# A change to a kernel

A Trainium2 kernel in Tile. Each change is traced through the code before it is run; then its result is given, and at the end why.

## The inputs

From the reference program:

~~~python
D_MODEL = 1024
BATCH = 1
SEQ = 512
DEPTH = 1
DEC_BATCH = 8
DEC_SEQ = 16
PAST_LEN = 256
CHUNK = 64
SB_HEADS = 6
SB_DIM = 64
SB_WIDTH = SB_HEADS * SB_DIM
SB_BLOCK = 128
POOL_WINDOWS = (2, 4, 8, 16)
POOL_GROUPS = 4
POOL_GDIM = 64
POOL_WIDTH = POOL_GROUPS * POOL_GDIM
POOL_HIST = max(POOL_WINDOWS) - 1
GLA_HEADS = 4
GLA_DK = 96
GLA_DV = 96
GLA_KW = GLA_HEADS * GLA_DK
GLA_VW = GLA_HEADS * GLA_DV
GLA_RANK = 16
GLA_TAU = 16.0
N_BRANCH = 3
MEM_LEN = 256
X_HEADS = 4
X_DIM = D_MODEL // X_HEADS
FF = -(-8 * D_MODEL // (3 * 256)) * 256
EPS = 1e-6
IN_SPLITS = (SB_WIDTH, SB_WIDTH, SB_WIDTH, POOL_WIDTH, GLA_KW, GLA_KW, GLA_VW, GLA_VW, GLA_RANK, D_MODEL, D_MODEL, D_MODEL)
IN_WIDTH = 3 * SB_WIDTH + POOL_WIDTH + 2 * GLA_KW + 2 * GLA_VW + GLA_RANK + N_BRANCH * D_MODEL
kernel_name = 'stickbreak_pool_gla_hybrid_stream_step'
~~~

The reference program's inputs, by name, type and shape:

~~~text
x_prompt: float32 [1, 512, 1024]
x_sample: float32 [8, 16, 1024]
mem_prompt: float32 [1, 256, 1024]
cache_sb_k: float32 [1, 8, 256, 6, 64]
cache_sb_v: float32 [1, 8, 256, 6, 64]
state_pool: float32 [1, 8, 15, 256]
state_gla: float32 [1, 8, 4, 96, 96]
cache_mem_k: float32 [1, 8, 256, 4, 256]
cache_mem_v: float32 [1, 8, 256, 4, 256]
w_in: float32 [1, 1024, 6032]
w_gla_a2: float32 [1, 16, 384]
b_gla_a: float32 [1, 384]
gla_norm: float32 [1, 384]
w_pool: float32 [1, 4, 64, 64]
pool_scale: float32 [1, 256]
w_branch_a: float32 [1, 384, 1024]
w_branch_b: float32 [1, 256, 1024]
w_branch_c: float32 [1, 384, 1024]
w_mix_out: float32 [1, 1024, 1024]
mem_norm: float32 [1, 1024]
w_xq: float32 [1, 1024, 1024]
w_xk: float32 [1, 1024, 1024]
w_xv: float32 [1, 1024, 1024]
w_xo: float32 [1, 1024, 1024]
w_ffn_in: float32 [1, 1024, 5632]
w_ffn_out: float32 [1, 2816, 1024]
norm_mix_pre: float32 [1, 1024]
norm_mix_post: float32 [1, 1024]
norm_x_pre: float32 [1, 1024]
norm_x_post: float32 [1, 1024]
norm_ffn_pre: float32 [1, 1024]
norm_ffn_post: float32 [1, 1024]
~~~

## The kernel

This version passes the check below. Parts that the changes do not touch are left out, as marked.

~~~python
from contextlib import ExitStack
import concourse.bass as bass
import concourse.tile as tile
from concourse import bass_utils, mybir
from concourse.masks import make_identity
from concourse._compat import with_exitstack
F32 = mybir.dt.float32
F32R = mybir.dt.float32r
BF16 = mybir.dt.bfloat16
U32 = mybir.dt.uint32
AF = mybir.ActivationFunctionType
ALU = mybir.AluOpType
AX = mybir.AxisListType
P = 128
D = 1024
KT = 8
NT = 5
TOK = 640
HALF = 320
PARTS = ((0, 384), (384, 256))
NB = 8
EPS = 1e-6
SBW = 384
GW = 384
FF = 2816
# ... lines 26 to 37 left out
):
# ... lines 39 to 49 left out
    va = sbp.tile([P, NT, SBW], F32, name="va")
    p0 = open_pool("p0", "right")
    nc.scalar.preload_act_table_set("natural_log_exp_and_others")
    def bank(shape, tag="z", name="ps"):
        bufs = {"g": 2, "t": 2, "z": 2, "o": 2}[tag]
        return psum.tile(shape, F32, tag=tag, bufs=bufs, name=name)
# ... lines 56 to 80 left out
    def load_w8(w2d, cols, name, eng=None):
        return [load_w(w2d, 0, 4, cols, name + "a", eng), load_w(w2d, 4, 4, cols, name + "b", eng)]
    def load_w512(w2d, c0, cw, name):
        return [load_w(w2d, 2 * j, 2, [(c0, cw)], f"{name}{j}") for j in range(4)]
    def products(ps, todo, late, mid=None):
# ... lines 86 to 94 left out
    def gemm_nat(ps, xh, xl, t0, slots, c0, cw, late=None, mid=None):
        todo = []
        for wh, wl, k0, nk in slots:
            for kk in range(nk):
                k = k0 + kk
                ah, al = xh[:, k, t0:t0 + P], xl[:, k, t0:t0 + P]
                bh, bl = wh[:, kk, c0:c0 + cw], wl[:, kk, c0:c0 + cw]
                todo.append(((ah, bh), (ah, bl), (al, bh)))
        products(ps, todo, late, mid)
    def gemm_T(ps, slots, c0, xh, xl, t0, n, late=None):
# ... lines 105 to 112 left out
    def split(h, l, src):
        nc.scalar.copy(h, src)
        nc.vector.tensor_tensor(l, src, h.bitcast(F32), ALU.subtract)
# ... lines 116 to 132 left out
        nc.scalar.activation(junk, src, AF.Square, accum_out=ss)
        return rstd_of(ss, 1, D)
    def gain_tile(pool, g, tag, bufs=1):
# ... lines 136 to 148 left out
        for b, tp in enumerate(tps):
            split(dst_h[:, 4 * b:4 * b + 4, t0:t0 + P], dst_l[:, 4 * b:4 * b + 4, t0:t0 + P], tp)
    def normed(wpool, src, gain, bufs=2, xn=None):
# ... lines 152 to 163 left out
    def norm_T(wpool, src, gain, dst_h, dst_l, t0, bufs=2):
# ... lines 165 to 167 left out
    ident = const.tile([P, P], F32, name="ident")
# ... lines 169 to 178 left out
    hT_h = hpool.tile([P, KT, TOK], F32R, tag="th", name="hT_h")
    hT_l = hpool.tile([P, KT, TOK], F32R, tag="tl", name="hT_l")
    w_in2 = w_in[0]
    widths = [276] * 5 + [278] * 2
    def load_nat(c, raw=False):
        p0_, p1_ = sum(widths[:c]), sum(widths[:c + 1])
        cols, o = [], 0
        for w0_, wn in ((768, 384), (1408, 768), (2944, 16), (2176, 768)):
            lo, hi = max(o, p0_), min(o + wn, p1_)
            if lo < hi:
                cols.append((w0_ + lo - o, hi - lo))
# ... lines 190 to 192 left out
        return load_w8(w_in2, cols, f"n{c}")
    xts = [p0.tile([P, D], F32, tag="xt", bufs=3, name="xt") for i in range(NT)]
# ... lines 195 to 199 left out
    for i in range(2, NT):
# ... lines 201 to 205 left out
    for i in range(NT):
        xn = p0.tile([P, D], F32, tag="xn", bufs=3, name="xn")
# ... lines 208 to 233 left out
    seg = tmpc.tile([P, NB, 16], F32, name="seg")
    nc.gpsimd.memset(seg, 1.0)
    sel(seg, [[-16, NB], [0, 16]], 0, 1)
    sel(seg, [[16, NB], [0, 16]], 15, -1)
# ... lines 238 to 244 left out
    bmask = const.tile([P, NB], F32, name="bmask")
    nc.vector.tensor_copy(bmask, seg[:, :, 0])
    tmpc.release()
    gmask = const.tile([P, 2, NB], F32, name="gmask")
    nc.gpsimd.memset(gmask, 1.0)
    sel(gmask, [[128, 2], [-32, NB]], 0, 1)
    sel(gmask, [[-128, 2], [32, NB]], 31, -1)
# ... lines 252 to 271 left out
    qk_nat = natc.tile([P, NT, 2 * GW], F32, name="qk_nat")
    vg_nat = natc.tile([P, NT, 2 * GW], F32, name="vg_nat")
    lr_nat = natc.tile([P, NT, 16], F32, name="lr_nat")
    oa_h = oab.tile([P, 3, TOK], F32R, name="oa_h")
    oa_l = oab.tile([P, 3, TOK], F32R, name="oa_l")
# ... lines 277 to 285 left out
    for g, w in enumerate((2, 4, 8, 16)):
        f, r = g // 2, (g % 2) * 64
        nc.gpsimd.memset(rc[r:r + 64, f, :], 1.0 / w)
        for p_ in range(w - 1):
            nc.gpsimd.memset(rc[r:r + 64, f, p_:p_ + 1], 1.0 / (p_ + 1))
    w_in2 = w_in[0]
    regions = ((0, 384, va), (384, 1152, qk_nat), (1152, 1168, lr_nat), (1168, 1936, vg_nat))
    def nat_unit(c, ws, i, late=None):
        p0_, p1_ = sum(widths[:c]), sum(widths[:c + 1])
        ps = bank([P, p1_ - p0_], "g", "ps_n")
        gemm_nat(ps, hT_h, hT_l, i * P, ws, 0, p1_ - p0_, late)
        for r0, r1, dst in regions:
            lo, hi = max(r0, p0_), min(r1, p1_)
            if lo < hi:
                nc.scalar.copy(dst[:, i, lo - r0:hi - r0], ps[:, lo - p0_:hi - p0_])
    def proj_nat(c):
        ws = load_nat(c)
        for i in range(NT):
            nat_unit(c, ws, i)
    for c, i in ((0, 0), (0, 1), (1, 0), (1, 1), (0, 2), (1, 2), (0, 3), (1, 3), (0, 4), (1, 4)):
        nat_unit(c, (w_n0, w_n1)[c], i, 1 if i < 2 else None)
    U_p = poolw.tile([P, 2, 527], F32, name="U_p")
    U_s = poolw.tile([P, 2, NB, 31], F32, name="U_s")
    usc = poolw.tile([P, 2, P], F32, name="usc")
    nc.gpsimd.memset(U_p[:, :, 0:15], 0.0)
    hist = poolw.tile([NB * 15, 256], F32, name="hist")
    nc.sync.dma_start(hist, state_pool[0].rearrange("b j c -> (b j) c"))
    for f in range(2):
        tp = bank([P, P], "t", "tp_h")
        nc.tensor.transpose(tp[:, 0:120], hist[:, f * P:(f + 1) * P], ident[:120, :120])
        nc.vector.tensor_copy(U_s[:, f, :, 0:15], tp[:, 0:120].rearrange("p (b j) -> p b j", j=15))
    ws = load_w8(w_in2, [(1152, 256)], "u")
    for f in range(2):
        for half in range(2):
            ps = bank([P, HALF], "g", "ps_u")
            gemm_T(ps, ws, f * P, hT_h, hT_l, half * HALF, HALF)
            if half == 0:
                nc.scalar.copy(U_p[:, f, 15:335], ps)
            else:
                nc.scalar.copy(U_p[:, f, 335:527], ps[:, 0:192])
                nc.scalar.copy(usc[:, f, :], ps[:, 192:320])
# ... lines 327 to 329 left out
    A_s = poolw.tile([P, 2, NB, 31], F32, name="A_s")
    B_s = poolw.tile([P, 2, NB, 31], F32, name="B_s")
# ... lines 332 to 363 left out
    for t_i in range(2):
        un = poolw.tile([P, 256], F32, tag="un", bufs=2, name="un")
        tp = bank([P, 256], "t", "tp_u")
        for f in range(2):
            src = U_p[:, f, 399:527] if t_i == 0 else usc[:, f, :]
            nc.tensor.transpose(tp[:, f * P:(f + 1) * P], src, ident)
# ... lines 370 to 372 left out
        else:
            for b in range(NB):
                nc.sync.dma_start(pool_s[0, b], un[16 * b + 1:16 * b + 16, :])
    for c in range(3):
        ws = load_w8(w_in2, [(c * 256, 256)], f"qk{c}")
        for f in range(2):
            ft = 2 * c + f
            for half in range(2):
                ps = bank([P, HALF], "g", "ps_qk")
                gemm_T(ps, ws, f * P, hT_h, hT_l, half * HALF, HALF)
                dst = qkT[:, ft, half * HALF:(half + 1) * HALF]
                if ft < 3:
                    nc.scalar.mul(dst, ps, 0.125)
                else:
                    nc.any.tensor_copy(dst, ps)
    for i in range(NT):
        tp = bank([P, SBW], "t", "tp_k")
        for p_ in range(3):
            nc.tensor.transpose(tp[:, p_ * P:(p_ + 1) * P], qkT[:, 3 + p_, i * P:(i + 1) * P], ident)
        kst = poolw.tile([P, SBW], F32, tag="kst", bufs=2, name="kst")
        nc.any.tensor_copy(kst, tp)
        if i < 4:
            nc.sync.dma_start(sbk_p[0, 0, i * P:(i + 1) * P].rearrange("t h d -> t (h d)"), kst)
            nc.sync.dma_start(sbv_p[0, 0, i * P:(i + 1) * P].rearrange("t h d -> t (h d)"), va[:, i, :])
        else:
            nc.sync.dma_start(sbk_s[0].rearrange("b t h d -> (b t) (h d)"), kst)
            nc.sync.dma_start(sbv_s[0].rearrange("b t h d -> (b t) (h d)"), va[:, i, :])
    poolw.release()
    sbw = open_pool("sbw", "right")
    def softplus(z, n):
        t = sbw.tile([P, 512], F32, tag="t", bufs=3, name="sp")[:, 0:n]
# ... lines 404 to 408 left out
    def stick(z, t, m, n):
        w = sbw.tile([P, 512], F32, tag="w", bufs=3, name="w")[:, 0:m * n]
# ... lines 411 to 416 left out
    wTs, oacc = {}, {}
# ... lines 418 to 423 left out
    class PromptUnit:
        def __init__(self, i, ev, od):
            self.i, self.n, self.hs = i, (i + 1) * P, (ev, od)
        def scores(self):
            i, n = self.i, self.n
            m = len(self.hs[0])
            zs = [bank([P, 512], "z", "z")[:, 0:m * n] for _ in range(2)]
            for j in range(m):
                for r in range(2):
                    p_, rs = self.hs[r][j] // 2, slice(64 * r, 64 * r + 64)
                    nc.tensor.matmul(zs[r][:, j * n:(j + 1) * n], qkT[rs, p_, i * P:(i + 1) * P],
                                     qkT[rs, 3 + p_, 0:n], start=True, stop=True)
            self.w = []
            for z in zs:
# ... lines 438 to 440 left out
                mask_diag(w, i, m, n)
                self.w.append(w)
        def turn(self):
            for r, w in enumerate(self.w):
                hs = self.hs[r]
                tp = bank([P, 512], "t", "tp_w")
                for k in range(len(hs) * (self.i + 1)):
                    nc.tensor.transpose(tp[:, k * P:(k + 1) * P], w[:, k * P:(k + 1) * P], ident)
                wT = sbw.tile([P, 512], F32, tag="wT", bufs=2, name="wT")
                if r:
                    nc.scalar.copy(wT[:, 0:len(hs) * self.n], tp[:, 0:len(hs) * self.n])
                else:
                    nc.vector.tensor_copy(wT[:, 0:len(hs) * self.n], tp[:, 0:len(hs) * self.n])
                for j, h in enumerate(hs):
# ... lines 455 to 480 stand in the diff
            for half in range(2):
                tp = bank([P, 2, 2, P], "t", "tp_kc")
                for j in range(2):
                    for t_ in range(2):
                        nc.tensor.transpose(tp[:, j, t_, :], self.kn[:, 2 * half + j, t_, :], ident)
                if half:
                    nc.scalar.copy(kt[:, 2:4, 0:256], tp.rearrange("p j t k -> p j (t k)"))
                else:
                    nc.vector.tensor_copy(kt[:, 0:2, 0:256], tp.rearrange("p j t k -> p j (t k)"))
            nc.gpsimd.tensor_copy(kt[:, :, 256:272],
                                  qkT[:, 3 + p_, 512 + 64 * g:576 + 64 * g].rearrange("p (j q) -> p j q", q=16))
            self.bdq = bdq = sbw.tile([P, 4, 32], F32, tag="bdq", bufs=2, name="bdq")
            nc.gpsimd.memset(bdq, 0.0)
            for r in range(2):
                rs = slice(64 * r, 64 * r + 64)
# ... lines 496 to 502 stand in the diff
            t = softplus(z, 272)
            nc.vector.tensor_tensor(t[:, 256:272], t[:, 256:272], smask, ALU.mult)
            self.w = w = stick(z, t, 1, 272)
            nc.vector.copy_predicated(w[:, 256:272], invm.bitcast(U32), zero16)
            self.we = we = sbw.tile([P, NB, 16], F32, tag="we", bufs=2, name="we")
            nc.vector.tensor_tensor(we, w[:, None, 256:272].broadcast_to([P, NB, 16]),
                                    gmask[:, self.g, :, None].broadcast_to([P, NB, 16]), ALU.mult)
        def turn(self):
            tp = bank([P, 3, P], "t", "tp_ws")
            for k in range(2):
                nc.tensor.transpose(tp[:, k, :], self.w[:, k * P:(k + 1) * P], ident)
            nc.tensor.transpose(tp[:, 2, :], self.we.rearrange("p b k -> p (b k)"), ident)
            self.wT = sbw.tile([P, 3, P], F32, tag="wT", bufs=2, name="wTs")
            nc.vector.tensor_copy(self.wT, tp)
        def out(self):
            po = bank([P, P], "g", "pos")
            nc.tensor.matmul(po, self.wT[:, 2, :], va[:, 4, self.p_ * P:(self.p_ + 1) * P], start=True, stop=False)
            for k in range(2):
                for j in range(4):
                    js = slice(32 * j, 32 * j + 32)
                    nc.tensor.matmul(po[js, :], self.wT[:, k, js], self.vn[:, j, k, :], start=False, stop=(k == 1))
            self.on = sbw.tile([P, P], F32, tag="on", bufs=1, name="on")
            nc.scalar.copy(self.on, po)
        def back(self):
            po = bank([P, P], "g", "tp_on")
            nc.tensor.transpose(po, self.on, ident)
            pv = po.rearrange("p (j r q) -> p j r q", r=2, q=16)
            for r in range(2):
                rs = slice(64 * r, 64 * r + 64)
                cs = slice(512 + 64 * self.g, 576 + 64 * self.g)
                split(oa_h[rs, self.p_, cs].rearrange("p (j q) -> p j q", q=16),
                      oa_l[rs, self.p_, cs].rearrange("p (j q) -> p j q", q=16), pv[rs, :, r, :])
    invm = const.tile([P, 16], F32, name="invm")
    nc.vector.tensor_scalar(invm, smask, -1.0, 1.0, ALU.mult, ALU.add)
    zero16 = const.tile([P, 16], F32, name="zero16")
    nc.gpsimd.memset(zero16, 0.0)
# ... lines 539 to 561 stand in the diff
                    ws[c] = load_nat(c)
# ... lines 563 to 575 stand in the diff
    mrg = mrgp.tile([P, KT, TOK], F32, name="mrg")
    brp = open_pool("brp", "right")
    glw = open_pool("glw", "right")
    S = None
    def gla_prep(i):
        sample = i == 4
        qT = glw.tile([96, 4, P], F32, tag="qT", bufs=2, name="qT")
        kT = glw.tile([96, 4, P], F32, tag="kT", bufs=2, name="kT")
        tp = bank([96, 4, P], "t", "tp_q")
        for h in range(4):
            nc.tensor.transpose(tp[:, h, :], qk_nat[:, i, h * 96:(h + 1) * 96], ident)
        nc.scalar.mul(qT, tp, 96 ** -0.5)
        tp = bank([96, 4, P], "t", "tp_k")
        for h in range(4):
            nc.tensor.transpose(tp[:, h, :], qk_nat[:, i, GW + h * 96:GW + (h + 1) * 96], ident)
        nc.scalar.copy(kT, tp)
        tp = bank([16, P], "t", "tp_lr")
        nc.tensor.transpose(tp, lr_nat[:, i, :], ident)
        lrT = glw.tile([17, P], F32, tag="lrT", name="lrT")
        nc.gpsimd.memset(lrT, 1.0)
        nc.scalar.copy(lrT[0:16, :], tp)
# ... lines 597 to 608 left out
        nc.scalar.copy(bT, pb)
        E = glw.tile([96, 4, P], F32, tag="E", bufs=2, name="E")
# ... lines 611 to 616 left out
        eL = glw.tile([96, 4, NB], F32, tag="eL", bufs=2, name="eL")
# ... lines 618 to 621 left out
        nc.vector.tensor_tensor(E, E, qT, ALU.mult)
        return qT, kT, bT, E, eL
    def gla_main(i, pre, S):
        sample = i == 4
        levels = (8, 4, 2, 1) if sample else (64, 32, 16, 8, 4, 2, 1)
        qT, kT, bT, E, eL = pre
# ... lines 628 to 632 left out
        for h in range(4):
            nc.tensor.matmul(pa[:, h, :], kT[:, h, :], qT[:, h, :], start=True, stop=True)
        nc.vector.tensor_tensor(attT, pa, ident[:, None, :].broadcast_to([P, 4, P]), ALU.mult)
        for hh in levels:
            nb = 64 // hh
            nk = P - hh
            X = glw.tile([96, 4, P], F32, tag="X", bufs=2, name="X")
            def vw(t):
                return t.rearrange("p h (n two c) -> p (h n) two c", two=2, c=hh)
            bv, xv, kv, qv = vw(bT), vw(X), vw(kT), vw(qT)
            ref = bv[:, :, 0, hh - 1:hh].broadcast_to([96, 4 * nb, hh])
            if hh == 1:
                nc.vector.tensor_tensor(xv[:, :, 1, :], bv[:, :, 1, :], ref, ALU.subtract)
                nc.scalar.activation(xv[:, :, 1, :], xv[:, :, 1, :], AF.Exp, scale=1.0 / TAU)
                nc.gpsimd.tensor_copy(xv[:, :, 0, :], kv[:, :, 0, :])
            else:
                nc.vector.tensor_tensor(xv[:, :, 0, :], ref, bv[:, :, 0, :], ALU.subtract)
                nc.vector.tensor_tensor(xv[:, :, 1, :], bv[:, :, 1, :], ref, ALU.subtract)
                nc.scalar.activation(X, X, AF.Exp, scale=1.0 / TAU)
                nc.vector.tensor_tensor(xv[:, :, 0, :], xv[:, :, 0, :], kv[:, :, 0, :], ALU.mult)
            nc.vector.tensor_tensor(xv[:, :, 1, :], xv[:, :, 1, :], qv[:, :, 1, :], ALU.mult)
# ... lines 654 to 660 left out
        po = bank([P, 4, 96], "o", "po_g")
        if sample:
            for h in range(4):
                hs = slice(h * 96, (h + 1) * 96)
                nc.tensor.matmul(po[:, h, :], attT[:, h, :], v[:, hs], start=True, stop=False)
                qp = glw.tile([96, NB, 32], F32, tag="X", bufs=2, name="qp")
# ... lines 667 to 671 left out
                for q in range(2):
                    bs = slice(4 * q, 4 * q + 4)
                    st = glw.tile([96, 4, 96], F32, tag="st", bufs=1, name="st")
                    nc.sync.dma_start(st, state_gla[0, bs, h].rearrange("b k v -> k b v"))
                    for b in range(4 * q, 4 * q + 4):
                        j = b // 2
                        nc.tensor.matmul(po[32 * j:32 * j + 32, h, :], qp[:, b, :], st[:, b - 4 * q, :],
                                         start=False, stop=(b % 2 == 1))
                    ve = glw.tile([P, 4, 96], F32, tag="X", bufs=2, name="ve")
                    nc.vector.tensor_tensor(ve, v[:, None, hs].broadcast_to([P, 4, 96]),
                                            bmask[:, bs, None].broadcast_to([P, 4, 96]), ALU.mult)
                    pk = bank([96, 4, 96], "o", "pk")
                    nc.tensor.matmul(pk, kd[:, hs], ve, start=True, stop=True)
                    for b in range(4):
                        nc.vector.scalar_tensor_tensor(st[:, b, :], st[:, b, :], eL[:, h, 4 * q + b:4 * q + b + 1],
                                                       pk[:, b, :], ALU.mult, ALU.add)
                    nc.sync.dma_start(gla_s[0, bs, h].rearrange("b k v -> k b v"), st)
            S_new = None
        else:
            for h in range(4):
                hs = slice(h * 96, (h + 1) * 96)
                nc.tensor.matmul(po[:, h, :], attT[:, h, :], v[:, hs], start=True, stop=(S is None))
                if S is not None:
                    nc.tensor.matmul(po[:, h, :], E[:, h, :], S[:, h, :], start=False, stop=True)
            pk = bank([96, 4, 96], "o", "pk")
            for h in range(4):
                hs = slice(h * 96, (h + 1) * 96)
                nc.tensor.matmul(pk[:, h, :], kd[:, hs], v[:, hs], start=True, stop=True)
# ... lines 700 to 707 left out
                nc.sync.dma_start(gla_p[0, 0].rearrange("h k v -> k h v"), S_new)
        nc.scalar.activation(sg, gc, AF.Exp, scale=-1.0)
        nc.vector.tensor_scalar(sg, sg, 2.0 ** 63, None, ALU.min)
        nc.scalar.activation(sg, sg, AF.Ln, bias=1.0)
        nc.scalar.activation(sg, sg, AF.Exp, scale=-1.0)
        nc.vector.tensor_tensor(sg, sg, gc, ALU.mult)
        nc.vector.tensor_tensor(sg, sg, gn, ALU.mult)
        sq = glw.tile([P, GW], F32, tag="la", name="sq")
        nc.scalar.activation(sq, po, AF.Square)
        ss = stat.tile([P, 4], F32, tag="ss4", name="ss4")
        nc.vector.tensor_reduce(ss, sq.rearrange("p (h d) -> p h d", h=4), AX.X, ALU.add)
        r = rstd_of(ss, 4, 96)
        nc.vector.tensor_tensor(gc.rearrange("p (h d) -> p h d", h=4), po,
                                r[:, :, None].broadcast_to([P, 4, 96]), ALU.mult)
        nc.vector.tensor_tensor(gc, gc, sg, ALU.mult)
# ... lines 723 to 730 stand in the diff
            gla_main(i, pre, None)
        else:
            S = gla_main(i, pre, S)
        pre = nxt
    glw.release()
    def branch(g0, w_b, kx, oh, ol, pool, name, mode, mh=None, ml=None):
        for c in range(4):
            wg = load_w8(w_in2, [(g0 + c * 256, 256)], f"g{name}{c}")
            wb = [load_w(w_b, 0, kx, [(c * 256, 256)], f"b{name}{c}")]
            for f in range(2):
                ft = 2 * c + f
                for half in range(2):
                    sl = slice(half * HALF, (half + 1) * HALF)
                    ps = bank([P, HALF], "g", "ps_g")
# ... lines 745 to 758 left out
                    if mode == "last":
                        split(mh[:, ft, sl], ml[:, ft, sl], m)
    branch(2960, w_branch_a[0], 3, oa_h, oa_l, brp, "a", "first")
# ... lines 762 to 765 left out
    for i in range(NT):
        tp = bank([P, 3, P], "t", "tp_oc")
        for p_ in range(3):
            nc.tensor.transpose(tp[:, p_, :], vg_nat[:, i, GW + p_ * P:GW + (p_ + 1) * P], ident)
        split(oc_h[:, :, i * P:(i + 1) * P], oc_l[:, :, i * P:(i + 1) * P], tp)
# ... lines 771 to 773 left out
    mT_h = mpool.tile([P, KT, TOK], F32R, name="mT_h")
    mT_l = mpool.tile([P, KT, TOK], F32R, name="mT_l")
# ... lines 776 to 780 left out
    X = resid.tile([P, NT, D], F32, name="X")
    ypool = open_pool("ypool", "right")
    Y = ypool.tile([P, NT, D], F32, name="Y")
    for i in range(NT):
        nc.sync.dma_start(X[:, i, :], x_rows(i))
    class ProjD:
        def __init__(self, w2d, xh, xl, Y, wpool, gain, name):
            self.w2d, self.xh, self.xl, self.Y, self.wpool, self.gain, self.name = w2d, xh, xl, Y, wpool, gain, name
            self.ssp = stat.tile([P, NT, 2], F32, tag="ssp", bufs=2, name="ssp")
            self.ws = load_w512(w2d, 0, 512, name + "0")
        def unit(self, i, c, mid=None):
            ps = bank([P, 512], "g", "ps_d")
            gemm_nat(ps, self.xh, self.xl, i * P, self.ws, 0, 512, None, mid)
            junk = self.wpool.tile([P, 512], F32, tag="junk", bufs=1, name="junk")
            nc.scalar.activation(junk, ps, AF.Square, accum_out=self.ssp[:, i, c:c + 1])
            cs = slice(c * 512, (c + 1) * 512)
            nc.vector.tensor_tensor(self.Y[:, i, cs], ps, self.gain[:, cs], ALU.mult)
        def start(self, i):
            self.unit(i, 0)
        def finish(self, wpool, gain2, done, order=tuple(range(NT)), in_y=False):
            self.ws = load_w512(self.w2d, 512, 512, self.name + "1")
            res = self.Y if in_y else X
            xns = {}
            for j, i in enumerate(order):
                self.unit(i, 1, (lambda: done(order[j - 2], xns[order[j - 2]])) if j > 1 else None)
                ss = stat.tile([P, 1], F32, tag="ss", name="ss")
                nc.vector.tensor_reduce(ss, self.ssp[:, i, :], AX.X, ALU.add)
                r = rstd_of(ss, 1, D)
                for cs in (slice(0, 512), slice(512, D)):
# ... lines 810 to 816 left out
    xT_h = hpool.tile([P, KT, TOK], F32R, tag="th", name="xT_h")
    xT_l = hpool.tile([P, KT, TOK], F32R, tag="tl", name="xT_l")
# ... lines 819 to 821 left out
    for i in range(NT):
# ... lines 823 to 826 left out
    qT = xap.tile([P, KT, 656], F32, name="qT")
    mkT = xap.tile([P, KT, 256], F32, name="mkT")
    mv = xap.tile([P, 2, D], F32, name="mv")
    nc.gpsimd.memset(qT[:, :, 640:656], 0.0)
    def proj_q():
        chunks = {}
        def load(c):
            chunks[c] = load_w8(w_xq[0], [(c * 256, 256)], f"xq{c}")
        def unit(c, f, part):
            t0, n = PARTS[part]
            ps = bank([P, n], "g", "ps_xq")
            gemm_T(ps, chunks[c], f * P, xT_h, xT_l, t0, n, 1 if c < 2 else None)
            nc.scalar.mul(qT[:, 2 * c + f, t0:t0 + n], ps, 1.0 / 16.0)
        for c in range(2):
            load(c)
        for part in range(2):
            for c in range(2):
                for f in range(2):
                    unit(c, f, part)
# ... lines 846 to 850 left out
        for c in range(2, 4):
            load(c)
            if c == 3:
                mem = mem_norm_T()
            for f in range(2):
                for part in range(2):
                    unit(c, f, part)
        return mem
    def mem_norm_T():
        mkp = open_pool("mkp", "right")
        memT_h = mkp.tile([P, KT, 256], F32R, name="memT_h")
        memT_l = mkp.tile([P, KT, 256], F32R, name="memT_l")
        mw = open_pool("mw", "right")
        gm = gain_tile(mw, mem_norm, "gm")
        for i in range(2):
            xt = mw.tile([P, D], F32, tag="xt", bufs=1, name="mt")
            nc.sync.dma_start(xt, mem_prompt[0, i * P:(i + 1) * P, :])
            norm_T(mw, xt, gm, memT_h, memT_l, i * P)
        mw.release()
        return mkp, memT_h, memT_l
    xw = open_pool("xw")
    mkp, memT_h, memT_l = proj_q()
    xsw = open_pool("xsw", "right")
    oT_h = hpool.tile([P, KT, TOK], F32R, tag="th", name="oT_h")
    oT_l = hpool.tile([P, KT, TOK], F32R, tag="tl", name="oT_l")
    def softmax(ps, n):
        mx = stat.tile([P, n], F32, tag=f"mx{n}", name="mx")
        nc.vector.tensor_reduce(mx, ps, AX.X, ALU.max)
        nc.vector.tensor_scalar(mx, mx, -1.0, None, ALU.mult)
        pr = xw.tile([P, 2, 256], F32, tag="pr", bufs=2, name="pr")
        sm = stat.tile([P, n], F32, tag=f"sm{n}", name="sm")
        for j in range(n):
            nc.scalar.activation(pr[:, j, :], ps[:, j, :], AF.Exp, bias=mx[:, j:j + 1],
                                 accum_out=sm[:, j:j + 1])
        nc.vector.reciprocal(sm, sm)
# ... lines 886 to 957 stand in the diff
            for dk in range(2):
                k = 4 * hp + 2 * j + dk
                nc.tensor.matmul(ps[:, j, :], qT[:, k, i * P:(i + 1) * P], mkT[:, k, :],
                                 start=(dk == 0), stop=(dk == 1))
        return softmax(ps, 2)
    def xp_out(i, hp, pr):
        tp = bank([P, 2, 2, P], "t", "tp_p")
        for j in range(2):
            for m in range(2):
                nc.tensor.transpose(tp[:, j, m, :], pr[:, j, m * P:(m + 1) * P], ident)
        pT = xw.tile([P, 2, 2, P], F32, tag="pT", bufs=2, name="pT")
        nc.any.tensor_copy(pT, tp)
        po = bank([P, 4, P], "o", "xo")
        for j in range(2):
            for dk in range(2):
                for m in range(2):
                    c0 = (2 * hp + j) * 256 + dk * P
# ... lines 975 to 991 stand in the diff
    Y = ypool.tile([P, NT, D], F32, name="Y2")
    nw = open_pool("nw2", "right")
    g1 = gain_tile(nw, norm_x_post, "g1")
    g2 = gain_tile(nw, norm_ffn_pre, "g2")
    xo = ProjD(w_xo[0], oT_h, oT_l, Y, nw, g1, "xo")
    pend = None
    ready = [4]
    for u in range(8):
        pr = xp_score(u // 2, u % 2)
        if u % 2 and ready:
            xo.start(ready.pop())
        if pend:
            xp_out(*pend)
            if pend[1]:
                ready.append(pend[0])
        pend = (u // 2, u % 2, pr)
    xp_out(*pend)
# ... lines 1009 to 1014 left out
    fT_h = fpool.tile([P, KT, TOK], F32R, name="fT_h")
    fT_l = fpool.tile([P, KT, TOK], F32R, name="fT_l")
    xd = tc.dram_tile([NT, P, D], F32, name="xd")
# ... lines 1018 to 1024 left out
    def after_xo(i, xn):
        for b, tp in enumerate(transposed(xn)):
            ks = slice(4 * b, 4 * b + 4)
            nc.scalar.copy(x32(i)[:, ks, :], tp)
            src = tp.rearrange("p k (two c) -> p k two c", two=2) if i == 4 else tp
            split(cols(fT_h[:, ks], i), cols(fT_l[:, ks], i), src)
# ... lines 1031 to 1035 left out
    Y = X
# ... lines 1037 to 1044 left out
    def s_prep(a, b, o):
# ... lines 1046 to 1050 left out
        split(S_h[:, 0:8, o:o + w], S_l[:, 0:8, o:o + w], b)
        split(S_h[:, 8:16, o:o + w], S_l[:, 8:16, o:o + w], a)
    def gt(k):
        return [(t[:, k, 0:512], t[:, k, 512:TOK]) for t in (ga_h, ga_l)]
    def g_split(k, s):
        (ph_, sh_), (pl_, sl_) = gt(k)
        two = lambda t: t.rearrange("p (t c) -> p t c", t=2)
        split(two(ph_), two(pl_), s[:, :, 64:H2])
        split(two(sh_), two(sl_), s[:, :, 0:64])
# ... lines 1060 to 1063 left out
    class Unit:
        def __init__(self, n, k):
            self.n, self.k, self.w = n, k, {}
        def load(self):
            wv = w1.rearrange("(k p) c -> p k c", p=P)
            c0 = self.n * P
            self.ra = ring.tile([P, 2, 4, P], F32, tag="raw", bufs=3, name="ra")
            self.rb = ring.tile([P, 2, 4, P], F32, tag="raw", bufs=3, name="rb")
            for j in range(2):
                nc.sync.dma_start(self.ra[:, j], wv[:, 0:4, c0 + j * FF:c0 + j * FF + P])
            for j in range(2):
                nc.sync.dma_start(self.rb[:, j], wv[:, 4:8, c0 + (1 - j) * FF:c0 + (1 - j) * FF + P])
# ... lines 1076 to 1083 left out
        def parts(self, which):
            src, names = {"ra": (self.ra, ("P1", "P6")), "ta": (self.ta, ("P5", "P7")),
                          "rb": (self.rb, ("P3", "P2")), "t4": (self.t4, ("P4",))}[which]
            pool, tags, bufs = (fpool, ("t4h", "t4l"), 1) if which == "t4" else (ring, ("wh", "wl"), 4)
            h = pool.tile(list(src.shape), F32R, tag=tags[0], bufs=bufs, name="wh_f")
            l = pool.tile(list(src.shape), F32R, tag=tags[1], bufs=bufs, name="wl_f")
            split(h, l, src)
            for j, nm in enumerate(names):
                self.w[nm] = (h[:, j], l[:, j])
        def mm(self, nm, ps, start, stop=True):
# ... lines 1094 to 1101 left out
        def p1(self):
# ... lines 1103 to 1105 left out
            nc.scalar.copy(self.p1s, self.X)
        def p6(self):
            self.mm("P6", self.X, False)
            self.u2 = fpool.tile([P, H2], F32, tag="u2", bufs=1, name="u2")
            nc.scalar.copy(self.u2, self.X)
# ... lines 1111 to 1117 left out
        def p5(self):
# ... lines 1119 to 1121 left out
            nc.scalar.copy(self.p5s, self.Zb)
# ... lines 1123 to 1133 left out
    def plain_units(mids):
        ws = [load_w8(w1, [(k * P, P), (FF + k * P, P)], f"f{k}") for k in range(2)]
        st = [fpool.tile([P, 2, H2], F32, tag="sc"[k], bufs=1, name="s") for k in range(2)]
        for part, (t0, w) in enumerate(PARTS):
            sl = slice(t0, t0 + w)
            for k in range(2):
                s = st[k].rearrange("p t c -> p (t c)")
                pg = bank([P, w], "gz"[k], "pg")
                gemm_T(pg, ws[k], 0, fT_h, fT_l, t0, w, 1)
                with tc.issue_after(xo.exp.ins):
                    nc.scalar.activation(s[:, sl], pg, AF.Silu)
                pu = bank([P, w], "go"[k], "pu")
                gemm_T(pu, ws[k], P, fT_h, fT_l, t0, w, 1)
                nc.vector.tensor_tensor(s[:, sl], pu, s[:, sl], ALU.mult)
                if part == 0:
                    mids[k]()
                else:
                    g_split(k, st[k])
    def w2_load(n):
        return load_raw(w2, n, 1, [(0, D)], f"o{n}")
# ... lines 1154 to 1163 left out
    ssp = stat.tile([P, NT, 3], F32, tag="sspf", bufs=1, name="sspf")
    units, n = [], 0
    for ph, nk in enumerate(PHASES):
        units.append([Unit(n + k, k) for k in range(nk)])
        n += nk
    flat = [u for ph in units for u in ph]
# ... lines 1170 to 1172 left out
    for ph, nk in enumerate(PHASES):
        us = units[ph]
        if ph == 0:
            plain_units(s_mid)
            us = us[2:]
            us[0].load()
# ... lines 1179 to 1181 left out
        with tc.manual_schedule(engines={mybir.EngineType.PE}):
            for j, u in enumerate(us):
                nx_ = us[j + 1] if j + 1 < len(us) else None
                if nx_:
                    nx_.load()
# ... lines 1187 to 1224 left out
        n0 = units[ph][0].n
        wo = [w2_parts(w2_load(n0 + k)) for k in range(nk)]
        nxt = units[ph + 1][0] if not last_ph else None
        if last_ph:
            Xr = hpool.tile([P, NT, D], F32, tag="th", name="Xr")
            for i in range(NT):
                nc.sync.dma_start(Xr[:, i, :], xd[i])
        else:
            nxt.load()
        def finish(i, part, n):
            c0, w, ps = part
            cs = slice(c0, c0 + w)
            dst = Y[:, i, cs]
            if ph == 0:
                nc.scalar.copy(dst, ps)
                return
            if not last_ph:
                nc.vector.tensor_tensor(dst, ps, dst, addop)
                return
            y = fw.tile([P, 512], F32, tag="y", bufs=2, name="y")[:, 0:w]
            nc.vector.tensor_tensor(y, ps, dst, addop)
            nc.vector.tensor_tensor(dst, y, g_post[:, cs], ALU.mult)
            junk = fw.tile([P, 512], F32, tag="junk", bufs=1, name="junk")
            nc.scalar.activation(junk[:, 0:w], y, AF.Square, accum_out=ssp[:, i, n:n + 1])
        with tc.manual_schedule(engines={mybir.EngineType.PE}):
            acc = [(0, 512, bank([P, 512], "zzoog"[i], "acc")) for i in range(NT)]
            early = nk - 2
            for k in range(early):
                for i in range(NT):
                    out_mms(i, k, wo[k], 0, 512, acc[i][2], k == 0, False)
            if not last_ph:
                for i in range(NT):
# ... lines 1257 to 1259 left out
                acc = [(512, 512, bank([P, 512], "zzoog"[i], "acc")) for i in range(NT)]
                for k in range(nk):
                    for i in range(NT):
# ... lines 1263 to 1265 left out
                nxt.sums()
# ... lines 1267 to 1308 left out
def kernel(**inputs):
# ... lines 1310 to 1316 left out
    for name in _INS:
        a = _np.ascontiguousarray(inputs[name])
        arrays[f"in_{name}_dram"] = a
        args.append(nc.dram_tensor(f"in_{name}_dram", a.shape, _mybir.dt.from_np(a.dtype), kind="ExternalInput").ap())
    for i, (shape, dtype) in enumerate(_OUTS):
        dt = _mybir.dt.from_np(_np.dtype(dtype))
        args.append(nc.dram_tensor(f"out_{i}_dram", shape, dt, kind="ExternalOutput").ap())
# ... lines 1324 to 1327 left out
~~~

## The check

Each version is built for the chip and then run in the instruction-level simulator with its race detector on. The run must end, and the outputs must be finite and agree with the reference within bounds. A version can fail by a data race, a semaphore race, a deadlock, NaN or inf, wrong values, a read of memory that it has not written, or a refusal by the build. The simulator fills memory that was never written with NaN and refuses most reads of bytes that still belong to an earlier tile. Tile gives a tile its slot at its first write; tiles of one tag take their slots in the order in which the code first writes them, while other ready work may be reordered; a deadlock over slots is found when the kernel is built.

## Change 1, to the kernel above

~~~diff
--- before.py
+++ after.py
@@ -455,26 +455,27 @@
                     wTs[self.i, h] = wT[:, j * self.n:(j + 1) * self.n]
         def out(self):
             i = self.i
-            if self.hs[0][0] == 0:
-                oacc[i] = bank([P, 3, P], "o", "po")
             for h in self.hs[0]:
                 p_ = h // 2
                 for k in range(i + 1):
                     for r in range(2):
-                        nc.tensor.matmul(oacc[i][64 * r:64 * r + 64, p_, :], va[:, k, (h + r) * 64:(h + r + 1) * 64],
+                        nc.tensor.matmul(po_acc[64 * r:64 * r + 64, p_, :], va[:, k, (h + r) * 64:(h + r + 1) * 64],
                                          wTs[i, h + r][:, k * P:(k + 1) * P], start=(k == 0), stop=(k == i))
             if self.hs[1][-1] == 5:
-                split(oa_h[:, :, i * P:(i + 1) * P], oa_l[:, :, i * P:(i + 1) * P], oacc[i])
+                split(oa_h[:, :, i * P:(i + 1) * P], oa_l[:, :, i * P:(i + 1) * P], po_acc)
     class SampleUnit:
         def __init__(self, p_, g):
             self.p_, self.g = p_, g
-        def load(self):
-            self.kn = sbw.tile([P, 4, 2, P], F32, tag="kn", bufs=1, name="kn")
-            self.vn = sbw.tile([P, 4, 2, P], F32, tag="vn", bufs=1, name="vn")
-            for src, dst in ((cache_sb_k, self.kn), (cache_sb_v, self.vn)):
-                for j in range(4):
-                    nc.sync.dma_start(dst[:, j], src[0, 4 * self.g + j, :, 2 * self.p_:2 * self.p_ + 2, :]
-                                      .rearrange("(t p) h d -> p t (h d)", p=P))
+        def load(self, v):
+            t = sbw.tile([P, 4, 2, P], F32, tag=("kn", "vn")[v], bufs=1, name=("kn", "vn")[v])
+            src = (cache_sb_k, cache_sb_v)[v]
+            for j in range(4):
+                nc.sync.dma_start(t[:, j], src[0, 4 * self.g + j, :, 2 * self.p_:2 * self.p_ + 2, :]
+                                  .rearrange("(t p) h d -> p t (h d)", p=P))
+            if v:
+                self.vn = t
+            else:
+                self.kn = t
         def keys(self):
             p_, g = self.p_, self.g
             self.kt = kt = sbw.tile([P, 4, 272], F32, tag="kt", bufs=1, name="kt")
@@ -496,7 +497,7 @@
                 nc.gpsimd.tensor_copy(bdq[rs, :, 16 * r:16 * r + 16],
                                       qkT[rs, p_, 512 + 64 * g:576 + 64 * g].rearrange("p (j q) -> p j q", q=16))
         def scores(self):
-            z = bank([P, 272], "z", "zs")
+            z = zs_acc
             for j in range(4):
                 nc.tensor.matmul(z[32 * j:32 * j + 32, :], self.bdq[:, j, :], self.kt[:, j, :],
                                  start=True, stop=True)
@@ -539,23 +540,31 @@
     pu = [PromptUnit(i, (h,), (h + 1,)) for i in (3, 2) for h in (0, 2, 4)]
     pu += [PromptUnit(1, (0, 2), (1, 3)), PromptUnit(1, (4,), (5,)), PromptUnit(0, (0, 2, 4), (1, 3, 5))]
     su = [SampleUnit(p_, g) for p_ in range(3) for g in range(2)]
-    units = []
-    for j in range(len(pu)):
-        units.append(pu[j])
-        if j < len(su):
-            units.append(su[j])
-    fill = [(c, i) for c in range(2, 5) for i in range(NT)]
+    units = pu[0:2]
+    for j in range(len(su)):
+        units += [su[j]] + pu[j + 2:j + 3]
+    units += pu[len(su) + 2:]
+    po_acc = bank([P, 3, P], "o", "po")
+    zs_acc = bank([P, 272], "o", "zs")
+    fill = [(c, i) for c in range(2, 6) for i in range(NT)][:18]
     ws = {}
-    su[0].load()
+    su[0].load(0)
+    su[0].load(1)
+    lag = 3
     with tc.manual_schedule(engines={mybir.EngineType.PE}):
-        su[0].keys()
         units[0].scores()
-        for j in range(1, len(units) + 2):
-            old = units[j - 2] if 2 <= j else None
+        for j in range(1, len(units) + lag):
+            old = units[j - lag] if lag <= j else None
+            nxt = units[j + 1] if j + 1 < len(units) else None
+            if isinstance(nxt, SampleUnit):
+                nxt.keys()
+                k = su.index(nxt) + 1
+                if k < len(su):
+                    su[k].load(0)
             if old:
                 old.turn()
-            if 3 <= j and isinstance(units[j - 3], SampleUnit):
-                units[j - 3].back()
+            if lag < j and isinstance(units[j - lag - 1], SampleUnit):
+                units[j - lag - 1].back()
             if fill:
                 c, i = fill.pop(0)
                 if i == 0:
@@ -563,13 +572,12 @@
                 nat_unit(c, ws[c], i)
             if old:
                 old.out()
+                if isinstance(old, SampleUnit):
+                    k = su.index(old) + 1
+                    if k < len(su):
+                        su[k].load(1)
             if j < len(units):
                 units[j].scores()
-                if isinstance(units[j], SampleUnit):
-                    k = su.index(units[j]) + 1
-                    if k < len(su):
-                        su[k].load()
-                        su[k].keys()
     sbw.release()
     sbp.release()
     mrgp = open_pool("mrgp", "right")
@@ -723,8 +731,9 @@
         return S_new
     order = (0, 1, 4, 2, 3)
     pre = gla_prep(0)
-    for c in range(5, 7):
-        proj_nat(c)
+    for i in range(3, NT):
+        nat_unit(5, ws[5], i)
+    proj_nat(6)
     for j, i in enumerate(order):
         nxt = gla_prep(order[j + 1]) if j + 1 < NT else None
         if i == 4:
@@ -886,72 +895,91 @@
         for j in range(n):
             nc.vector.tensor_scalar(pr[:, j, :], pr[:, j, :], sm[:, j:j + 1], None, ALU.mult)
         return pr
-    def xs_load(b):
-        kT = xsw.tile([P, KT, 256], F32, tag="kTs", bufs=1, name="kTs")
-        kc = [xsw.tile([P, D], F32, tag="kc", bufs=2, name="kc") for _ in range(2)]
-        vc = [xsw.tile([P, D], F32, tag="vc", bufs=2, name="vc") for _ in range(2)]
-        for src, dst in ((cache_mem_k, kc), (cache_mem_v, vc)):
-            for i in range(2):
-                nc.sync.dma_start(dst[i], src[0, b, i * P:(i + 1) * P].rearrange("p h d -> p (h d)"))
-        for i in range(2):
+    PE = mybir.EngineType.PE
+    class Sample:
+        def __init__(self, b):
+            self.b, self.t0, self.kc, self.vc = b, 512 + 16 * b, [], []
+        def load(self, v, i):
+            t = xsw.tile([P, D], F32, tag=("kc", "vc")[v], bufs=2, name=("kc", "vc")[v])
+            src = (cache_mem_k, cache_mem_v)[v]
+            nc.sync.dma_start(t, src[0, self.b, i * P:(i + 1) * P].rearrange("p h d -> p (h d)"))
+            (self.kc, self.vc)[v].append(t)
+        def keys(self, i):
+            if i == 0:
+                self.kT = xsw.tile([P, KT, 256], F32, tag="kTs", bufs=1, name="kTs")
             for c in range(2):
                 tp = bank([P, 4, P], "t", "tp_ck")
                 for f in range(4):
-                    nc.tensor.transpose(tp[:, f, :], kc[i][:, (4 * c + f) * P:(4 * c + f + 1) * P], ident)
-                nc.any.tensor_copy(kT[:, 4 * c:4 * c + 4, i * P:(i + 1) * P], tp)
-        return kT, vc
-    def xs_score(b, st):
-        kT, vc = st
-        ps = bank([P, 1, 256], "z", "xss")
-        t0 = 512 + 16 * b
-        for dk in range(2):
-            for h in range(4):
-                nc.tensor.matmul(ps[32 * h:32 * h + 32, 0, :], qT[:, 2 * h + dk, t0:t0 + 32], kT[:, 2 * h + dk, :],
-                                 start=(dk == 0), stop=(dk == 1))
-        return softmax(ps, 1), vc
-    def xs_out(b, st):
-        pr, vc = st
-        t0 = 512 + 16 * b
-        tp = bank([P, 2, P], "t", "tp_sp")
-        for m in range(2):
-            nc.tensor.transpose(tp[:, m, :], pr[:, 0, m * P:(m + 1) * P], ident)
-        pT = xsw.tile([P, 2, P], F32, tag="pTs", bufs=1, name="pTs")
-        nc.any.tensor_copy(pT, tp)
-        po = bank([P, 256], "o", "xso")
-        for m in range(2):
-            for h in range(4):
-                nc.tensor.matmul(po[32 * h:32 * h + 32, :], pT[:, m, 32 * h:32 * h + 32],
-                                 vc[m][:, h * 256:(h + 1) * 256], start=(m == 0), stop=(m == 1))
-        on = xsw.tile([P, 256], F32, tag="on", bufs=1, name="on")
-        nc.any.tensor_copy(on, po)
-        tp = bank([P, 2, P], "t", "tp_so")
-        for dk in range(2):
-            nc.tensor.transpose(tp[:, dk, :], on[:, dk * P:(dk + 1) * P], ident)
-        src = tp.rearrange("p dk (h q) -> p dk h q", q=32)[:, :, :, 0:16]
-        def dst(t):
-            return t[:, :, t0:t0 + 16].rearrange("p (h dk) q -> p dk h q", dk=2)
-        split(dst(oT_h), dst(oT_l), src)
-    def mem_k(c):
-        ws = load_w8(w_xk[0], [(c * 256, 256)], f"xk{c}")
-        mkn = mkp.tile([P, 2, 256], F32, tag="mkn", bufs=1, name="mkn")
-        for i in range(2):
+                    nc.tensor.transpose(tp[:, f, :], self.kc[i][:, (4 * c + f) * P:(4 * c + f + 1) * P], ident)
+                dst = self.kT[:, 4 * c:4 * c + 4, i * P:(i + 1) * P]
+                if c:
+                    nc.vector.tensor_copy(dst, tp)
+                else:
+                    nc.scalar.copy(dst, tp)
+        def score(self):
+            ps = bank([P, 1, 256], "z", "xss")
+            for dk in range(2):
+                for h in range(4):
+                    nc.tensor.matmul(ps[32 * h:32 * h + 32, 0, :], qT[:, 2 * h + dk, self.t0:self.t0 + 32],
+                                     self.kT[:, 2 * h + dk, :], start=(dk == 0), stop=(dk == 1))
+            self.pr = softmax(ps, 1)
+        def weights(self):
+            tp = bank([P, 2, P], "z", "tp_sp")
+            for m in range(2):
+                nc.tensor.transpose(tp[:, m, :], self.pr[:, 0, m * P:(m + 1) * P], ident)
+            self.pT = xsw.tile([P, 2, P], F32, tag="pTs", bufs=1, name="pTs")
+            nc.vector.tensor_copy(self.pT, tp)
+        def out(self):
+            po = bank([P, 256], "o", "xso")
+            for m in range(2):
+                for h in range(4):
+                    nc.tensor.matmul(po[32 * h:32 * h + 32, :], self.pT[:, m, 32 * h:32 * h + 32],
+                                     self.vc[m][:, h * 256:(h + 1) * 256], start=(m == 0), stop=(m == 1))
+            self.on = xsw.tile([P, 256], F32, tag="on", bufs=1, name="on")
+            nc.scalar.copy(self.on, po)
+        def back(self):
+            tp = bank([P, 2, P], "o", "tp_so")
+            for dk in range(2):
+                nc.tensor.transpose(tp[:, dk, :], self.on[:, dk * P:(dk + 1) * P], ident)
+            src = tp.rearrange("p dk (h q) -> p dk h q", q=32)[:, :, :, 0:16]
+            def dst(t):
+                return t[:, :, self.t0:self.t0 + 16].rearrange("p (h dk) q -> p dk h q", dk=2)
+            split(dst(oT_h), dst(oT_l), src)
+    class MemK:
+        def __init__(self, c):
+            self.c = c
+        def unit(self, i):
+            c = self.c
+            if i == 0:
+                self.ws = load_w8(w_xk[0], [(c * 256, 256)], f"xk{c}")
+                self.mkn = mkp.tile([P, 2, 256], F32, tag="mkn", bufs=1, name="mkn")
             ps = bank([P, 256], "g", "ps_xk")
-            gemm_nat(ps, memT_h, memT_l, i * P, ws, 0, 256, 2 if c == 0 else None)
-            nc.scalar.copy(mkn[:, i, :], ps)
-        nc.sync.dma_start(memk_p[0, 0, :, c, :].rearrange("(i p) d -> p i d", p=P), mkn)
-        tp = bank([P, 2, 2, P], "t", "tp_mk")
-        for f in range(2):
-            for i in range(2):
-                nc.tensor.transpose(tp[:, f, i, :], mkn[:, i, f * P:(f + 1) * P], ident)
-        nc.any.tensor_copy(mkT[:, 2 * c:2 * c + 2, :], tp.rearrange("p f i m -> p f (i m)"))
-    def mem_v(c):
-        ws = load_w8(w_xv[0], [(c * 256, 256)], f"xv{c}")
-        for i in range(2):
+            gemm_nat(ps, memT_h, memT_l, i * P, self.ws, 0, 256, 2 if c == 0 else None)
+            nc.scalar.copy(self.mkn[:, i, :], ps)
+            if i:
+                nc.sync.dma_start(memk_p[0, 0, :, c, :].rearrange("(i p) d -> p i d", p=P), self.mkn)
+        def back(self):
+            c = self.c
+            tp = bank([P, 2, 2, P], "o", "tp_mk")
+            for f in range(2):
+                for i in range(2):
+                    nc.tensor.transpose(tp[:, f, i, :], self.mkn[:, i, f * P:(f + 1) * P], ident)
+            nc.vector.tensor_copy(mkT[:, 2 * c:2 * c + 2, :], tp.rearrange("p f i m -> p f (i m)"))
+    class MemV:
+        def __init__(self, c):
+            self.c = c
+        def unit(self, i):
+            c = self.c
+            if i == 0:
+                self.ws = load_w8(w_xv[0], [(c * 256, 256)], f"xv{c}")
             ps = bank([P, 256], "g", "ps_xv")
-            gemm_nat(ps, memT_h, memT_l, i * P, ws, 0, 256, 2 if c == 0 else None)
+            gemm_nat(ps, memT_h, memT_l, i * P, self.ws, 0, 256, 2 if c == 0 else None)
             nc.scalar.copy(mv[:, i, c * 256:(c + 1) * 256], ps)
-        nc.sync.dma_start(memv_p[0, 0, :, c, :].rearrange("(i p) d -> p i d", p=P),
-                          mv[:, :, c * 256:(c + 1) * 256])
+            if i:
+                nc.sync.dma_start(memv_p[0, 0, :, c, :].rearrange("(i p) d -> p i d", p=P),
+                                  mv[:, :, c * 256:(c + 1) * 256])
+        def back(self):
+            pass
     def xp_score(i, hp):
         ps = bank([P, 2, 256], "z", "xs")
         for j in range(2):
@@ -975,17 +1003,39 @@
                     nc.tensor.matmul(po[:, 2 * j + dk, :], mv[:, m, c0:c0 + P], pT[:, j, m, :],
                                      start=(m == 0), stop=(m == 1))
         split(oT_h[:, 4 * hp:4 * hp + 4, i * P:(i + 1) * P], oT_l[:, 4 * hp:4 * hp + 4, i * P:(i + 1) * P], po)
-    pend = None
-    ld = xs_load(0)
-    for u in range(NB):
-        sc = xs_score(u, ld)
+    sm = [Sample(b_) for b_ in range(NB)] + [None] * 2
+    mem = [MemK(c) for c in range(4)] + [MemV(c) for c in range(4)]
+    for v in range(2):
+        for i in range(2):
+            sm[0].load(v, i)
+    def keys(u, i):
+        if sm[u]:
+            sm[u].keys(i)
         if u + 1 < NB:
-            ld = xs_load(u + 1)
-        (mem_k if u < 4 else mem_v)(u % 4)
-        if pend:
-            xs_out(*pend)
-        pend = (u, sc)
-    xs_out(*pend)
+            sm[u + 1].load(0, i)
+    with tc.manual_schedule(engines={PE}):
+        keys(0, 0)
+        keys(0, 1)
+        for u in range(NB + 1):
+            if u < NB:
+                mem[u].unit(0)
+                keys(u + 1, 0)
+            if u:
+                mem[u - 1].back()
+            if u < NB:
+                sm[u].score()
+            if u:
+                sm[u - 1].out()
+                for i in range(2):
+                    if u < NB:
+                        sm[u].load(1, i)
+            if u < NB:
+                mem[u].unit(1)
+                keys(u + 1, 1)
+            if u:
+                sm[u - 1].back()
+            if u < NB:
+                sm[u].weights()
     xsw.release()
     mkp.release()
     ypool = open_pool("ypool2", "right")
~~~

### Trace

1. The hunks in order:
   - Hunk 1: `oacc[i]` becomes one `po_acc`, and `SampleUnit.load` splits by `v` into tags "kn" and "vn", one slot each.
   - Hunk 2: the sample scores bank becomes `zs_acc`.
   - Hunk 3: `units` is reordered, both shared banks take tag "o", `fill` becomes 18 entries over chunks 2 to 5, `lag = 3`, and `keys` moves.
   - Hunk 4: the second V load follows `old.out()`.
   - Hunk 5: `proj_nat(5)` becomes `nat_unit(5, ws[5], i)` for `range(3, NT)`, followed by `proj_nat(6)`.
   - Hunks 6 and 7: cross-attention becomes classes `Sample`, `MemK` and `MemV` under a manual PE order.

2. `po_acc`. Units run out in list order, so row block 3 collects h = 0, 2, 4 before `split(... po_acc)`, then blocks 2, 1 and 0. The next block's `start=True` overwrites the bank that the split reads. It is the same tile, so Tile orders that write after the read. Within a unit, the r = 0 and r = 1 groups stand at partitions 0 and 64, different quadrants. The Trainium skill, "PSUM — Partial Sum Buffer", says a first matmul clears bits only over its bank and written quadrants. Finished groups keep their data. No fault here.

3. Unit list. `pu` has 6 + 2 + 1 = 9 entries and `su` has 6. `units = pu[0:2]`, then six trips add one sample and `pu[j + 2:j + 3]`, that is pu2 to pu7, then `pu[8:]` adds pu8. The total is 2 + 12 + 1 = 15. The order is pu0, pu1, su0, pu2, su1, pu3, and so on to su5 (index 12), pu7 (13), pu8 (14).

4. Does tag "w" with `bufs=3` deadlock under a lag of 3? Prompt units write two w, samples one.
   - j=1: pu1's second w waits for pu0's first, read by `old.turn()` at j=3. On the way PE does su0's scores at j=2, which go to `zs_acc` and need no "z" bank.
   - j=3: pu0's turn comes before pu2's scores, so pu1's "z" banks are freed in time.
   - Middle, j=7 (pu4): it needs pu3's banks. pu3's w need pu2's, turned at j=6.
   - End, j=14 (pu8): it needs pu7's banks. pu7's w need pu6's, turned at j=14 ahead of `units[j].scores()`.
   
   Each wait points back in PE order, so there is no cycle.

5. Other one-slot tags. `kt` of su1 is written at j=3, after su0's scores at j=2. `kn` of su1 loads after `nxt.keys()` of su0. `vn` of su1 loads after su0's out at j=5. `on` is written at j=15 for su5 and read by `back` at j=16, inside the loop. wT is made and used in the same trip. All of these close.

6. `fill`. `[(c, i) for c in range(2, 6) for i in range(NT)][:18]` is chunks 2, 3 and 4 with i = 0 to 4 (15 entries), then (5,0), (5,1), (5,2). The loop is `for j in range(1, len(units) + lag)`, that is range(1, 18), j = 1 to 17: 17 trips. Each trip does `if fill:` and a single `fill.pop(0)`. Trip 1 takes (2,0), trip 9 takes (3,3), trip 16 takes (5,0) and loads `ws[5]`, trip 17 takes (5,1). One entry, (5,2), stays in the list. The old loop had 16 trips for 15 entries, so its constants agreed; here 18 meets 17.

7. Is (5,2) done elsewhere? After the loop come `sbw.release()` and `sbp.release()`; nothing printed there drains `fill`. Hunk 5 runs `for i in range(3, NT): nat_unit(5, ws[5], i)`, tokens 3 and 4 only. `proj_nat(6)` covers chunk 6. So `nat_unit(5, ..., 2)` never runs.

8. Which bytes? `widths` are 276 five times, then 278 twice, so chunk 5 spans 1380 to 1658. The region `(1168, 1936, vg_nat)` gives columns 212 to 490 of `vg_nat[:, 2, :]`. Chunk 4 ends at column 212 and chunk 6 starts at 490, so no neighbour covers them. Only `nat_unit` writes projections there. `gla_main(2)` uses v (left-out lines bind `v` and `gc`; `proj_nat` supplies `vg_nat`, and the later transpose reads `vg_nat[:, i, GW + ...]` for each i). That transpose alone touches columns 384 to 490 of i = 2. If the in-place gate result is written over them first, its inputs are the same missing columns. Either way the kernel reads 278 columns on 128 partitions that no instruction of this version filled.

9. Hunk 6, `kTs` with one slot: `keys(u + 1, 0)` comes before `sm[u].score()`. Its two transposes take the two "t" banks and their copies wait for `kTs`. PE then passes `mem[u - 1].back()` ("o") to `score`, which frees `kTs`; only after that does `keys(u + 1, 1)` ask for "t" again. No deadlock.

10. The rest of hunk 6: `kc` of u+1 loads after the transposes that read u's; `vc` loads after `sm[u - 1].out()`. At u=7, `keys(8, i)` meets `sm[8] = None` and 9 < 8 is false. At u=8, `mem[7].back()`, `out` and `back` finish. `mem[u - 1].back()`, `out` and `tp_so` share two "o" banks, each emptied by a copy or split that needs nothing later. Operands keep matmul output in PSUM and copies on ACT or DVE. This part closes.

11. Weighing: the missing (5,2) is fixed by Python counts and holds on every schedule. It should be met in `gla_main(2)`, third after blocks 0, 1 and 4, as a read of columns of `vg_nat` that are never written. Whether those bytes are fresh NaN or an earlier tile's cannot be told, because the allocation lines are left out. Either is first of all a read of unwritten memory; NaN in the output is the next likeliest form. The slot and bank reorderings are expected to hold.

Verdict before the run: it reads memory that it has not written, or goes out of bounds (chance of passing: 4 in 100).

### Result

The version read memory that it had not written, or went out of bounds.

~~~text
RuntimeError: Attempt to read data for sbuf tensor vg_nat_393 (id: 69) accessed memory that's partially uninitialized
~~~

## Trying a fix

Steps 6 to 8 already found this fault: 18 `fill` entries meet 17 trips, so (5, 2) stays behind while `range(3, NT)` starts one token block later. The message's `vg_nat`, "partially uninitialized", fits columns 212 to 490 of block 2.

~~~diff
--- before.py
+++ after.py
@@ -547,5 +547,5 @@
     po_acc = bank([P, 3, P], "o", "po")
     zs_acc = bank([P, 272], "o", "zs")
-    fill = [(c, i) for c in range(2, 6) for i in range(NT)][:18]
+    fill = [(c, i) for c in range(2, 6) for i in range(NT)][:17]
     ws = {}
     su[0].load(0)
@@ -732,5 +732,5 @@
     order = (0, 1, 4, 2, 3)
     pre = gla_prep(0)
-    for i in range(3, NT):
+    for i in range(2, NT):
         nat_unit(5, ws[5], i)
     proj_nat(6)
~~~

The 17 trips now use up 17 entries, ending with (5, 1), and the later loop takes blocks 2, 3 and 4, so chunk 5 is whole before `gla_main(2)`. `ws[5]` was already read after the loop, and no new tile or load is added. The remaining risk is a fault in the rebuilt cross-attention, which runs later than the failed read; its slots and orders were traced as closing. Chance of passing: 90 in 100.

The patched version passed the check.

The run confirms the count and shows no second fault in the simulator; the patched version was not run on a chip. The patch cures the fault and takes no unit out of the loop: (5, 2) was never popped, so no trip loses a unit that it ran. The line with `range(2, NT)` alone supplies the missing unit; `[:17]` only drops an entry that no trip popped. The forecast's "no new tile or load is added" is half false: the extra `nat_unit` writes one more PSUM tile, `ps = bank([P, p1_ - p0_], "g", "ps_n")`. No load is added.

## Why change 1 failed

The deciding rule is the code's count: a list popped once per trip and the later loop that takes the rest must together run every unit before its columns are read. Before the change, 16 trips drained 15 entries and `proj_nat(5)` did all five token blocks, so the two halves shared no chunk. On a chip the unwritten columns would hold whatever lay in SBUF and feed the output: harm, not run.

The trace in hindsight. The forecast was right, and by the true cause: step 6 made the count, and step 7 found that nothing else runs the unit.

False: step 11, "third after blocks 0, 1 and 4": in `order = (0, 1, 4, 2, 3)` block 2 is fourth. Step 9, "Its two transposes": `keys(u + 1, 0)` issues eight, four into each of two "t" banks.

Step 8 leaned on left-out lines for `v` and `gc`, and the reading instruction is not named. The result settles the doubt of step 11: the bytes were reported uninitialized, not as another tile's. The closings of steps 2 to 5, 9 and 10 are borne out by the patched version, which differs only in two lines; that is a result of the build and the simulator, not of a run on a chip.

To carry over. When a change splits work between a list popped once per loop trip and a later loop, count the trips against the entries and check that the later code runs every entry not popped.
